# A change to a kernel

A Trainium2 kernel in raw Bass. Each change is traced through the code before it is run; then its result is given, and at the end why.

## The inputs

From the reference program:

~~~python
D_MODEL = 1024
BATCH = 1
SEQ = 512
DEPTH = 2
N_MIXERS = 2
N_POOL_LAYERS = (DEPTH + 1) // 2
N_SGU_LAYERS = DEPTH // 2
POOL_WINDOWS = (2, 4, 8, 16)
POOL_GROUPS = 4
POOL_WIDTH = D_MODEL
POOL_GROUP_DIM = POOL_WIDTH // POOL_GROUPS
SGU_CHUNK = 128
SGU_HEADS = 4
SGU_WIDTH = 2 * D_MODEL
SGU_HEAD_DIM = SGU_WIDTH // SGU_HEADS
N_EXPERTS = 64
TOP_K = 8
N_GROUPS = 8
TOPK_GROUPS = 4
EXPERT_DIM = D_MODEL // 4
SHARED_DIM = EXPERT_DIM
ROUTED_SCALE = 2.5
EXPERT_BLOCK = 128
DEEPNORM_ALPHA = (2 * DEPTH) ** 0.25
DEEPNORM_BETA = (8 * DEPTH) ** -0.25
LN_EPS = 1e-5
kernel_name = "hybrid_pool_sgu_moe_deepnorm"
_drawn_inputs = setup_inputs
def setup_inputs(seed: int = 0) -> dict:
    key = jax.random.key(seed)
    keys = iter(jax.random.split(key, 32))
    def nrm(shape, scale):
        return jax.random.normal(next(keys), shape, jnp.float32) * scale
    beta = DEEPNORM_BETA
    return {
        "x": nrm((BATCH, SEQ, D_MODEL), 1.0),
        "pool_w_in": nrm((N_POOL_LAYERS, D_MODEL, POOL_WIDTH), D_MODEL ** -0.5),
        "pool_w_grp": nrm((N_POOL_LAYERS, POOL_GROUPS, POOL_GROUP_DIM, POOL_GROUP_DIM), POOL_GROUP_DIM ** -0.5),
        "pool_scale": 1.0 + nrm((N_POOL_LAYERS, POOL_WIDTH), 0.1),
        "pool_w_out": nrm((N_POOL_LAYERS, POOL_WIDTH, D_MODEL), beta * POOL_WIDTH ** -0.5),
        "sgu_w_in": nrm((N_SGU_LAYERS, D_MODEL, 2 * SGU_WIDTH), D_MODEL ** -0.5),
        "sgu_b_in": nrm((N_SGU_LAYERS, 2 * SGU_WIDTH), 0.02),
        "sgu_ln_g": 1.0 + nrm((N_SGU_LAYERS, SGU_WIDTH), 0.1),
        "sgu_ln_b": nrm((N_SGU_LAYERS, SGU_WIDTH), 0.02),
        "sgu_w_s": nrm((N_SGU_LAYERS, SGU_HEADS, SGU_CHUNK, SGU_CHUNK), SGU_CHUNK ** -0.5),
        "sgu_b_s": 1.0 + nrm((N_SGU_LAYERS, SGU_HEADS, SGU_CHUNK), 0.1),
        "sgu_w_out": nrm((N_SGU_LAYERS, SGU_WIDTH, D_MODEL), beta * SGU_WIDTH ** -0.5),
        "ln_mix_g": 1.0 + nrm((DEPTH, D_MODEL), 0.1),
        "ln_mix_b": nrm((DEPTH, D_MODEL), 0.02),
        "moe_w_router": nrm((DEPTH, D_MODEL, N_EXPERTS), D_MODEL ** -0.5),
        "moe_router_bias": nrm((DEPTH, N_EXPERTS), 0.01),
        "moe_w_gate": nrm((DEPTH, N_EXPERTS, D_MODEL, EXPERT_DIM), D_MODEL ** -0.5),
        "moe_w_up": nrm((DEPTH, N_EXPERTS, D_MODEL, EXPERT_DIM), D_MODEL ** -0.5),
        "moe_w_down": nrm((DEPTH, N_EXPERTS, EXPERT_DIM, D_MODEL), beta * EXPERT_DIM ** -0.5),
        "moe_sh_gate": nrm((DEPTH, D_MODEL, SHARED_DIM), D_MODEL ** -0.5),
        "moe_sh_up": nrm((DEPTH, D_MODEL, SHARED_DIM), D_MODEL ** -0.5),
        "moe_sh_down": nrm((DEPTH, SHARED_DIM, D_MODEL), beta * SHARED_DIM ** -0.5),
        "ln_ffn_g": 1.0 + nrm((DEPTH, D_MODEL), 0.1),
        "ln_ffn_b": nrm((DEPTH, D_MODEL), 0.02),
    }
def setup_inputs(seed=0):
    import zlib
    import numpy as np
    out = dict(_drawn_inputs(seed))
    spreads = {}
    factors = {'sgu_b_in': 3.479, 'sgu_ln_b': 4.292}
    for name, (base, spread) in spreads.items():
        noise = np.random.default_rng([zlib.crc32(name.encode()), seed]).standard_normal(out[name].shape)
        drawn = base * np.exp(spread * noise) if base else spread * noise
        out[name] = __import__('jax').numpy.asarray(drawn.astype(out[name].dtype))
    for name, factor in factors.items():
        out[name] = (out[name] * factor).astype(out[name].dtype)
    return out
~~~

## The kernel

This version passes the check below. Parts that the changes do not touch are left out, as marked.

~~~python
from contextlib import ExitStack
import concourse.bass as bass
from concourse import mybir
ALU = mybir.AluOpType
ACT = mybir.ActivationFunctionType
AX = mybir.AxisListType
F32 = mybir.dt.float32
U32 = mybir.dt.uint32
I32 = mybir.dt.int32
P = 128
BANK = 512
CAP = 112
RING = 12
WAYS = 4
LATE = 8192
LN_EPS = 1e-5
ROUTED_SCALE = 2.5
WINDOWS = (2, 4, 8, 16)
def count(i, r, div=1, mul=1):
    return i * (mul // div) + mul * (r // div)
def wait(eng, sem, value):
    if isinstance(value, int) and value <= 0:
        return
    eng.wait_ge(sem, value)
def hybrid_trunk(nc, x, pool_w_in, pool_w_grp, pool_scale, pool_w_out, sgu_w_in, sgu_b_in, sgu_ln_g, sgu_ln_b,
                 sgu_w_s, sgu_b_s, sgu_w_out, ln_mix_g, ln_mix_b, moe_w_router, moe_router_bias, moe_w_gate,
                 moe_w_up, moe_w_down, moe_sh_gate, moe_sh_up, moe_sh_down, ln_ffn_g, ln_ffn_b, out):
    _, S, D = x.shape
    DEPTH, E, _, F = moe_w_gate.shape
    T = S // P
    K = D // P
    J = F // P
    TOP = 8
    NG = 8
    EG = E // NG
    TOPG = 4
    SW = sgu_w_in.shape[2] // 2
    KS = SW // P
    HEADS = sgu_w_s.shape[1]
    ALPHA = (2 * DEPTH) ** 0.25
    HALF = D // 2
    PASSES = -(-S // CAP)
    assert D == 1024 and S == 512 and F == 256 and E == 64 and SW == 2048 and RING == 3 * WAYS
    UNIT = 2 * D
    MIX_UNITS = (4 + 1 + 4 + 3, 8 + 8 + 8 + 3)
    MIX_BASE = (0, MIX_UNITS[0] + 3 * E)
    MOE_BASE = (MIX_UNITS[0], MIX_BASE[1] + MIX_UNITS[1])
    x1_dram = [nc.dram_tensor(f"mixed_rows_{l}", [S, D], F32, kind="Internal").ap() for l in range(DEPTH)]
    picked_dram = [nc.dram_tensor(f"picked_rows_{l}", [S * TOP, D], F32, kind="Internal").ap() for l in range(DEPTH)]
    with ExitStack() as ctx:
        def sb(name, shape, dt=F32):
            return ctx.enter_context(nc.sbuf_tensor(name, shape, dt))
        def sem(name):
            return ctx.enter_context(nc.semaphore(name))
        ps = [ctx.enter_context(nc.psum_tensor(f"ps{i}", [P, BANK], F32)) for i in range(8)]
# ... lines 56 to 59 left out
        before = sb("before", [P, P])
# ... lines 61 to 77 left out
        WORK = 18432
        work = sb("work", [P, WORK])
        def area(at, *dims):
            n = 1
            for d in dims:
                n *= d
            assert at + n <= WORK
            v = work[:, at:at + n]
            if len(dims) == 2:
                v = v.rearrange("p (a b) -> p a b", a=dims[0])
            if len(dims) == 3:
                v = v.rearrange("p (a b c) -> p a b c", a=dims[0], b=dims[1])
            return v, at + n
        gain_shift, end = area(0, 2, D)
        ZP = 16 + S
# ... lines 93 to 105 left out
        xg, at = area(end, 2, D)
# ... lines 107 to 117 left out
        scores, r_at = area(at, T, E)
# ... lines 119 to 142 left out
        dve_step = sem("dve_step")
        act_step = sem("act_step")
        out_stored = sem("out_stored")
        o_step = sem("o_step")
        pool_step = sem("pool_step")
        z_ps, z_sb, pooled_ok, grp_ps, grp_sb = map(sem, ("z_ps", "z_sb", "pooled_ok", "grp_ps", "grp_sb"))
        bias_in = [sem("bias_in0"), sem("bias_in1")]
        v_ps, v_add, v_sb, v_var, v_std, v_ok = map(sem, ("v_ps", "v_add", "v_sb", "v_var", "v_std", "v_ok"))
        ws_in, ws_cut, ws_ps, ws_ok, wsum_ps, wsum_ok = map(sem, ("ws_in", "ws_cut", "ws_ps", "ws_ok", "wsum_ps", "wsum_ok"))
        u_ps, u_sb, sp_ps, gated_ok = map(sem, ("u_ps", "u_sb", "sp_ps", "gated_ok"))
        names = ("mix_ps mix_res "
                 "x1_stored slots_ok logit_ps score_ok chosen_ok pos_ps table_ok zeroed shg_ps sh_sil_ok sh_h_ok shy_ps base_ok "
                 "onehot_ok idx_ps idx_ok gath0 gath1 t_ps xgt_a xgt_b h_ps silu_ok h_ok y_ps ya yb scat0 scat1 "
                 "rows0 rows1 rows2 rows3 rows_used "
                 "o_w o_onehot o_idx_ps o_idx o_gath o_t o_xgt_a o_xgt_b o_h o_silu o_hok o_y o_ya o_yb o_scat o_done").split()
        L = [{n: sem(f"{n}_{l}") for n in names} for l in range(DEPTH)]
        norm_var, norm_std, norm_done = map(sem, ("norm_var", "norm_std", "norm_done"))
        x_turned, xT_a, xT_b = map(sem, ("x_turned", "xT_a", "xT_b"))
        def landed_count(n):
            return 16 * (n // RING + 1)
        def expert_unit(l, i, r, k):
            n = MOE_BASE[l] + 3 * r + k
            return n % RING, i * 4 + landed_count(n)
        def gate_up_view(place):
            return ring[:, place, :].rearrange("p (c f) -> p c f", c=K)
        def down_view(place):
            return ring[:, place, :].rearrange("p (j d) -> p j d", j=J)
        block = ctx.enter_context(nc.Block())
        @block.sync
        def _(sp):
# ... lines 173 to 208 left out
            def load_expert(l, i, r):
                e = i + r
                for k, w in enumerate((moe_w_gate, moe_w_up, moe_w_down)):
                    place, _ = expert_unit(l, 0, r, k)
                    src = w[l, bass.ds(e, 1)].rearrange("o (p c) f -> p (o c f)", p=P)
                    sp.dma_start(ring[:, place, :], src).then_inc(landed[place], 16)
            for l in range(DEPTH):
# ... lines 216 to 231 left out
                with sp.Fori(1, E // WAYS) as body:
                    i = body * WAYS
                    for r in range(WAYS):
                        sp.wait_ge(s["h_ps"], count(i, r) - WAYS + 1)
                        sp.wait_ge(s["y_ps"], count(i, r) - WAYS + 1)
                        load_expert(l, i, r)
                sp.wait_ge(s["table_ok"], 2)
                n_most = sp.value_load(most_i[0:1, 0:1], min_val=0, max_val=S)
                with sp.If(n_most > CAP):
                    sp.wait_ge(s["y_ps"], E)
                    with sp.Fori(0, E) as e:
                        n_e = sp.value_load(counts_i[0:1, bass.ds(e, 1)], min_val=0, max_val=S)
                        with sp.If(n_e > CAP):
                            for k, w in enumerate((moe_w_gate, moe_w_up, moe_w_down)):
                                src = w[l, bass.ds(e, 1)].rearrange("o (p c) f -> p (o c f)", p=P)
                                sp.dma_start(ring[:, k, :], src).then_inc(s["o_w"], 16)
                            sp.wait_ge(s["o_y"], e * (PASSES - 1) + (PASSES - 1))
                            sp.sem_inc(o_step, 1)
                        with sp.Else():
                            sp.sem_inc(s["o_w"], 48)
                            sp.nop()
# ... lines 253 to 260 left out
        def _(pool):
# ... lines 262 to 277 left out
            gp.iota(tok_id[:, :], pattern=[[P, T]], base=-LATE, channel_multiplier=1,
                    allow_small_or_imprecise_dtypes=True).then_inc(consts, 1)
            gp.iota(tok_row[:, :], pattern=[[P * TOP, T]], base=-LATE, channel_multiplier=TOP,
                    allow_small_or_imprecise_dtypes=True).then_inc(consts, 1)
            gp.iota(edge, pattern=[[0, len(WINDOWS)], [1, 16]], base=1, channel_multiplier=0,
                    allow_small_or_imprecise_dtypes=True).then_inc(consts, 1)
            last_token = pool.to_reg(S - 1)
            last_row = pool.to_reg(S * TOP - 1)
            def load_gain_shift(g, b):
                pool.dma_start(gain_shift[:, 0, :], g.partition_broadcast(P)).then_inc(gain_in, 16)
                pool.dma_start(gain_shift[:, 1, :], b.partition_broadcast(P)).then_inc(gain_in, 16)
            def gather(s, i, r):
                e = count(i, r)
                pool.wait_ge(s["idx_ok"], e * 2 + 2)
                wait(pool, s["t_ps"], e - 1)
                b = r % 2
                pool.sem_inc(pool_step, 1)
                pool.indirect_dma_start(
                    out=xg[0:CAP, b, :], out_offset=None, in_=x1_dram[l][:, :],
                    in_offset=bass.IndirectOffsetOnAxis(ap=idx[r % 4][0:CAP, 0:1], axis=0),
                    bounds_check=last_token, oob_is_err=False).then_inc((s["gath0"], s["gath1"])[b], 16)
            def scatter(s, i, r):
                e = count(i, r)
                pool.wait_ge(s["ya"], e + 1)
                pool.wait_ge(s["yb"], e + 1)
                b = r % 2
                pool.sem_inc(pool_step, 1)
                pool.indirect_dma_start(
                    out=picked_dram[l][:, :],
                    out_offset=bass.IndirectOffsetOnAxis(ap=idx[r % 4][0:CAP, 1:2], axis=0),
                    in_=y_sb[0:CAP, b, :], in_offset=None,
                    bounds_check=last_row, oob_is_err=False).then_inc((s["scat0"], s["scat1"])[b], 16)
            for l in range(DEPTH):
# ... lines 311 to 329 left out
                for t in range(T):
                    pool.wait_ge(norm_done, 2 * l * T + t + 1)
                    pool.dma_start(x1_dram[l][t * P:(t + 1) * P, :], x_tok[:, t, :]).then_inc(s["x1_stored"], 16)
                load_gain_shift(ln_ffn_g[l], ln_ffn_b[l])
                gp.memset(xg[:, :, :], 0.0).then_inc(s["zeroed"], 1)
                gp.iota(slot_no, pattern=[[1, CAP]], base=0, channel_multiplier=0,
                        allow_small_or_imprecise_dtypes=True).then_inc(s["slots_ok"], 1)
                pool.wait_ge(s["zeroed"], 1)
                pool.wait_ge(s["x1_stored"], 16 * T)
                for i in range(-3, WAYS):
                    gather(s, 0, i + 3)
# ... lines 341 to 352 left out
                with pool.If(n_most > CAP):
                    pool.wait_ge(s["scat0"], 8 * E)
                    pool.wait_ge(s["scat1"], 8 * E)
                    with pool.Fori(0, E) as e:
                        n_e = pool.value_load(counts_i[0:1, bass.ds(e, 1)], min_val=0, max_val=S)
                        with pool.If(n_e > CAP):
                            for p in range(PASSES - 1):
                                q = e * (PASSES - 1) + p
                                pool.wait_ge(s["o_idx"], q * 2 + 2)
                                pool.sem_inc(pool_step, 1)
                                pool.indirect_dma_start(
                                    out=xg[0:CAP, 0, :], out_offset=None, in_=x1_dram[l][:, :],
                                    in_offset=bass.IndirectOffsetOnAxis(ap=idx[0][0:CAP, 0:1], axis=0),
                                    bounds_check=last_token, oob_is_err=False).then_inc(s["o_gath"], 16)
                                pool.wait_ge(s["o_ya"], q + 1)
                                pool.wait_ge(s["o_yb"], q + 1)
                                pool.sem_inc(pool_step, 1)
                                pool.indirect_dma_start(
                                    out=picked_dram[l][:, :],
                                    out_offset=bass.IndirectOffsetOnAxis(ap=idx[0][0:CAP, 1:2], axis=0),
                                    in_=y_sb[0:CAP, 0, :], in_offset=None,
                                    bounds_check=last_row, oob_is_err=False).then_inc(s["o_scat"], 16)
                                pool.wait_ge(s["o_scat"], q * 16 + 16)
                        with pool.Else():
                            pool.sem_inc(s["o_gath"], 16 * (PASSES - 1))
                            pool.sem_inc(s["o_scat"], 16 * (PASSES - 1))
                        pool.nop()
                with pool.Else():
                    pool.nop()
                pool.sem_inc(s["o_done"], 1)
        @block.scalar
        def _(act):
            sc = nc.scalar
            chain = [0]
            def link(ins):
                chain[0] += 1
                ins.then_inc(act_step, 1)
                act.wait_ge(act_step, chain[0])
# ... lines 391 to 399 left out
            SMALL_ALL = 16 * (5 + DEPTH)
            def turn(q):
                for t in range(T):
                    act.wait_ge(x_turned, q * T + t + 1)
                    sc.activation(xT[:, 0:4, t * P:(t + 1) * P],
                                  ps[4 + 2 * (t % 2)][:, :].rearrange("p (c n) -> p c n", c=4), ACT.Copy).then_inc(xT_a, 1)
            def norm(q, tiles=range(T)):
                for t in tiles:
                    act.wait_ge(norm_var, q * T + t + 1)
                    if q == 0 and t == 0:
                        act.wait_ge(consts, 11)
                    sc.activation(std[:, t:t + 1], mv[:, t, 1:2], ACT.Sqrt, bias=eps[:, 0:1]).then_inc(norm_std, 1)
            def silu(s, i, r):
                e = count(i, r)
                act.wait_ge(s["h_ps"], e + 1)
                wait(act, s["h_ok"], e - 1)
                sc.activation(sil[:, r % 2, :], ps[r % 2][:, 0:J * CAP], ACT.Silu).then_inc(s["silu_ok"], 1)
            def xgt_half(s, i, r):
                e = count(i, r)
                act.wait_ge(s["t_ps"], e + 1)
                wait(act, s["h_ps"], e - 1)
                sc.activation(xgT[:, r % 2, 0:4, :], ps[4][:, 0:4 * CAP].rearrange("p (c n) -> p c n", c=4),
                              ACT.Copy).then_inc(s["xgt_a"], 1)
            def y_half(s, i, r):
                e = count(i, r)
                act.wait_ge(s["y_ps"], e + 1)
                act.wait_ge(s["idx_ok"], e * 2 + 2)
                wait(act, (s["scat0"], s["scat1"])[r % 2], count(i, r, 2, 16))
                sc.activation(y_sb[0:CAP, r % 2, 0:HALF], ps[2][0:CAP, :], ACT.Copy,
                              scale=gate_col[r % 4][0:CAP, 0:1]).then_inc(s["ya"], 1)
            for l in range(DEPTH):
# ... lines 431 to 449 left out
                else:
# ... lines 451 to 459 left out
                    for j in range(KS):
                        if j == 1:
                            for t in range(T):
                                act.wait_ge(v_var, t + 1)
                                sc.activation(std[:, t:t + 1], mv[:, t, 1:2], ACT.Sqrt, bias=eps[:, 0:1]).then_inc(v_std, 1)
                        act.wait_ge(u_ps, j + 1)
                        if j == 0:
                            act.wait_ge(ws_ps, 1)
                        sc.activation(gT[:, j, :], ps[4 + j % 2][:, :], ACT.Gelu_apprx_tanh,
                                      bias=sgu_cols[:, 0, j:j + 1]).then_inc(u_sb, 1)
                norm(2 * l)
                turn(2 * l + 1)
                act.wait_ge(s["logit_ps"], 1)
                sc.activation(scores.rearrange("p t e -> p (t e)"), ps[6][:, 0:T * E], ACT.Sigmoid).then_inc(s["score_ok"], 1)
                act.wait_ge(s["shg_ps"], 1)
                for j in range(J):
                    sc.activation(sh_sil[:, j, :], ps[j][:, :], ACT.Silu).then_inc(s["sh_sil_ok"], 1)
                for i in range(-3, WAYS):
                    if i >= -1:
# ... lines 479 to 496 left out
                with act.If(n_most > CAP):
                    with act.Fori(0, E) as e:
                        n_e = act.value_load(counts_i[0:1, bass.ds(e, 1)], min_val=0, max_val=S)
                        with act.If(n_e > CAP):
                            for p in range(PASSES - 1):
                                q = e * (PASSES - 1) + p
                                act.wait_ge(s["o_t"], q + 1)
                                sc.activation(xgT[:, 0, 0:4, :], ps[4][:, 0:4 * CAP].rearrange("p (c n) -> p c n", c=4),
                                              ACT.Copy).then_inc(s["o_xgt_a"], 1)
                                act.wait_ge(s["o_h"], q + 1)
                                sc.activation(sil[:, 0, :], ps[0][:, 0:J * CAP], ACT.Silu).then_inc(s["o_silu"], 1)
                                act.wait_ge(s["o_y"], q + 1)
                                sc.activation(y_sb[0:CAP, 0, 0:HALF], ps[2][0:CAP, :], ACT.Copy,
                                              scale=gate_col[0][0:CAP, 0:1]).then_inc(s["o_ya"], 1)
                        with act.Else():
                            act.sem_inc(s["o_xgt_a"], PASSES - 1)
                            act.sem_inc(s["o_silu"], PASSES - 1)
                            act.sem_inc(s["o_ya"], PASSES - 1)
# ... lines 515 to 518 left out
                act.wait_ge(s["scat1"], 8 * E)
                act.wait_ge(s["o_done"], 1)
                picks = picked_dram[l].rearrange("(t p k) d -> t k p d", t=T, k=TOP)
                for n in range(T * TOP):
# ... lines 523 to 530 left out
        def _(dve):
            ve = nc.vector
            chain = [0]
            def link(ins):
                chain[0] += 1
                ins.then_inc(dve_step, 1)
                dve.wait_ge(dve_step, chain[0])
            def turn(q):
                for t in range(T):
                    dve.wait_ge(x_turned, q * T + t + 1)
                    ve.tensor_copy(xT[:, 4:8, t * P:(t + 1) * P],
                                   ps[5 + 2 * (t % 2)][:, :].rearrange("p (c n) -> p c n", c=4)).then_inc(xT_b, 1)
            def norm_stats(q, t):
                for h in range(2):
                    link(ve.bn_stats(stats[:, t, h, :], x_tok[:, t, h * HALF:(h + 1) * HALF]))
                ve.bn_aggr(mv[:, t, :], stats[:, t, 0:2, :].rearrange("p a b -> p (a b)")).then_inc(norm_var, 1)
            def norm_apply(q, t):
                dve.wait_ge(norm_std, q * T + t + 1)
                link(ve.reciprocal(rstd[:, t:t + 1], std[:, t:t + 1]))
                xt = x_tok[:, t, :]
                link(ve.tensor_scalar(xt, xt, mv[:, t, 0:1], rstd[:, t:t + 1], ALU.subtract, ALU.mult))
                if t == 0:
                    dve.wait_ge(gain_in, 32 * (q + 1))
                link(ve.tensor_tensor(xt, xt, gain_shift[:, 0, :], ALU.mult))
                ve.tensor_tensor(xt, xt, gain_shift[:, 1, :], ALU.add).then_inc(norm_done, 1)
            def onehot_of(s, i, r):
                e = count(i, r)
                wait(dve, s["idx_ps"], e - 1)
                ve.tensor_tensor(onehot[:, r % 2, :, :], slot_no.unsqueeze(1).to_broadcast([P, T, CAP]),
                                 posm[:, :, bass.ds(e, 1)].to_broadcast([P, T, CAP]), ALU.is_equal).then_inc(s["onehot_ok"], 1)
            def indices(s, i, r):
                e = count(i, r)
                dve.wait_ge(s["idx_ps"], e + 1)
                wait(dve, (s["scat0"], s["scat1"])[r % 2], count(i, r, 2, 16) - 16)
                wait(dve, s["ya"], e - 3)
                wait(dve, s["yb"], e - 3)
                ve.tensor_scalar(idx[r % 4][0:CAP, :], ps[6][0:CAP, 0:2], float(LATE), None, ALU.add).then_inc(s["idx_ok"], 1)
                ve.tensor_copy(gate_col[r % 4][0:CAP, :], ps[6][0:CAP, 2:3]).then_inc(s["idx_ok"], 1)
            def product(s, i, r):
                e = count(i, r)
                dve.wait_ge(s["silu_ok"], e + 1)
                wait(dve, s["y_ps"], e - 1)
                ve.tensor_tensor(hT[:, r % 2, :, :].rearrange("p j n -> p (j n)"), sil[:, r % 2, :],
                                 ps[r % 2][:, J * CAP:2 * J * CAP], ALU.mult).then_inc(s["h_ok"], 1)
            def xgt_half(s, i, r):
                e = count(i, r)
                dve.wait_ge(s["t_ps"], e + 1)
                wait(dve, s["h_ps"], e - 1)
                ve.tensor_copy(xgT[:, r % 2, 4:8, :],
                               ps[5][:, 0:4 * CAP].rearrange("p (c n) -> p c n", c=4)).then_inc(s["xgt_b"], 1)
            def y_half(s, i, r):
                e = count(i, r)
                dve.wait_ge(s["y_ps"], e + 1)
                wait(dve, (s["scat0"], s["scat1"])[r % 2], count(i, r, 2, 16))
                ve.tensor_scalar(y_sb[0:CAP, r % 2, HALF:D], ps[3][0:CAP, :], gate_col[r % 4][0:CAP, 0:1], None,
                                 ALU.mult).then_inc(s["yb"], 1)
            def route(l):
                s = L[l]
                dve.wait_ge(s["score_ok"], 1)
                link(ve.tensor_tensor(biased, scores, rb[:, l, :].unsqueeze(1).to_broadcast([P, T, E]), ALU.add))
                for t in range(T):
                    for g in range(NG):
                        m = ve.max(top2[:, t * NG + g, :], biased[:, t, g * EG:(g + 1) * EG])
                link(m)
                link(ve.tensor_tensor(gscore.rearrange("p t g -> p (t g)"), top2[:, :, 0], top2[:, :, 1], ALU.add))
                other = gscore.unsqueeze(2).to_broadcast([P, T, NG, NG])
                own = gscore.unsqueeze(3).to_broadcast([P, T, NG, NG])
                ve.tensor_tensor(g_gt, other, own, ALU.is_gt)
                link(ve.tensor_tensor(g_eq, other, own, ALU.is_equal))
                link(ve.tensor_tensor(g_eq, g_eq, lower[:, :, :].unsqueeze(1).to_broadcast([P, T, NG, NG]), ALU.mult))
                link(ve.tensor_tensor(g_gt, g_gt, g_eq, ALU.add))
                link(ve.tensor_reduce(g_rank, g_gt, axis=AX.X, op=ALU.add))
                link(ve.tensor_scalar(g_sel, g_rank, TOPG - 0.5, None, ALU.is_lt))
                link(ve.tensor_scalar(g_pen, g_sel, -1.0, 1e30, ALU.add, ALU.mult))
                by_group = masked.rearrange("p t (g k) -> p t g k", g=NG)
                link(ve.tensor_tensor(by_group, biased.rearrange("p t (g k) -> p t g k", g=NG),
                                      g_sel.unsqueeze(3).to_broadcast([P, T, NG, EG]), ALU.mult))
                link(ve.tensor_tensor(by_group, by_group, g_pen.unsqueeze(3).to_broadcast([P, T, NG, EG]), ALU.add))
                for t in range(T):
                    m = ve.max(top8[:, t, :], masked[:, t, :])
                link(m)
                for t in range(T):
                    m = ve.match_replace(taken[:, t, :], top8[:, t, :], masked[:, t, :], -3e38)
                link(m)
                link(ve.tensor_tensor(chosen, taken, masked, ALU.not_equal))
                link(ve.tensor_tensor(scores, scores, chosen, ALU.mult))
                link(ve.tensor_reduce(gsum, scores, axis=AX.X, op=ALU.add))
                link(ve.reciprocal(grec, gsum))
                link(ve.tensor_scalar(grec, grec, ROUTED_SCALE, None, ALU.mult))
                columns = table.rearrange("p t (e k) -> p t e k", k=3)
                link(ve.tensor_tensor(columns[:, :, :, 2], scores, grec.unsqueeze(2).to_broadcast([P, T, E]), ALU.mult))
                m = ve.tensor_copy(columns[:, :, :, 0], tok_id[:, :].unsqueeze(2).to_broadcast([P, T, E]))
                m.then_inc(s["chosen_ok"], 1)
                src, step = chosen, 1
                spare = [cum_a, cum_b]
                while step < E:
                    dst = spare[0]
                    ve.tensor_copy(dst[:, :, 0:step], src[:, :, 0:step])
                    link(ve.tensor_tensor(dst[:, :, step:], src[:, :, step:], src[:, :, 0:E - step], ALU.add))
                    src, step = dst, 2 * step
                    spare.reverse()
                dst = spare[0]
                link(ve.tensor_tensor(dst, src, chosen, ALU.subtract))
                link(ve.tensor_tensor(columns[:, :, :, 1], dst, tok_row[:, :].unsqueeze(2).to_broadcast([P, T, E]), ALU.add))
            def place_tokens(l):
                s = L[l]
                dve.wait_ge(s["pos_ps"], 1)
                flat = posm.rearrange("p t e -> p (t e)")
                link(ve.scalar_tensor_tensor(out=flat, in0=ps[6][:, 0:T * E], scalar=1.0,
                                             in1=chosen.rearrange("p t e -> p (t e)"), op0=ALU.add, op1=ALU.mult))
                link(ve.tensor_scalar(flat, flat, -1.0, None, ALU.add))
                link(ve.reduce_max(most, ps[6][:, T * E:(T + 1) * E], axis=AX.X))
                ve.tensor_copy(most_i[:, :], most).then_inc(s["table_ok"], 1)
                ve.tensor_copy(counts_i[:, :], ps[6][:, T * E:(T + 1) * E]).then_inc(s["table_ok"], 1)
            dve.wait_ge(consts, 11)
            link(ve.reciprocal(edge, edge))
# ... lines 647 to 649 left out
            for l in range(DEPTH):
# ... lines 651 to 713 left out
                for j in range(J):
                    dve.wait_ge(s["shg_ps"], 2)
                    dve.wait_ge(s["sh_sil_ok"], j + 1)
                    ve.tensor_tensor(sh_hT[:, j, :], sh_sil[:, j, :], ps[2 + j][:, :], ALU.mult).then_inc(s["sh_h_ok"], 1)
                place_tokens(l)
                dve.wait_ge(s["slots_ok"], 1)
                dve.wait_ge(s["x1_stored"], 16 * T)
                for t in range(T):
                    for h in range(2):
                        dve.wait_ge(s["shy_ps"], 2 * t + h + 1)
                        xt = x_tok[:, t, h * HALF:(h + 1) * HALF]
                        m = ve.scalar_tensor_tensor(out=xt, in0=xt, scalar=ALPHA, in1=ps[2 * (t % 2) + h][:, :],
                                                    op0=ALU.mult, op1=ALU.add)
                        m.then_inc(s["base_ok"], 1)
                for i in range(-3, WAYS):
                    onehot_of(s, 0, i + 3)
# ... lines 730 to 754 left out
                with dve.If(n_most > CAP):
# ... lines 756 to 758 left out
                    with dve.Fori(0, E) as e:
                        n_e = dve.value_load(counts_i[0:1, bass.ds(e, 1)], min_val=0, max_val=S)
                        with dve.If(n_e > CAP):
                            for p in range(PASSES - 1):
# ... lines 763 to 769 left out
                                ve.tensor_scalar(idx[0][0:CAP, :], ps[6][0:CAP, 0:2], float(LATE), None,
                                                 ALU.add).then_inc(s["o_idx"], 1)
                                ve.tensor_copy(gate_col[0][0:CAP, :], ps[6][0:CAP, 2:3]).then_inc(s["o_idx"], 1)
                                dve.wait_ge(s["o_t"], q + 1)
                                ve.tensor_copy(xgT[:, 0, 4:8, :],
                                               ps[5][:, 0:4 * CAP].rearrange("p (c n) -> p c n", c=4)).then_inc(s["o_xgt_b"], 1)
                                dve.wait_ge(s["o_silu"], q + 1)
                                ve.tensor_tensor(hT[:, 0, :, :].rearrange("p j n -> p (j n)"), sil[:, 0, :],
                                                 ps[0][:, J * CAP:2 * J * CAP], ALU.mult).then_inc(s["o_hok"], 1)
                                dve.wait_ge(s["o_y"], q + 1)
                                dve.wait_ge(s["o_idx"], q * 2 + 2)
                                ve.tensor_scalar(y_sb[0:CAP, 0, HALF:D], ps[3][0:CAP, :], gate_col[0][0:CAP, 0:1],
                                                 None, ALU.mult).then_inc(s["o_yb"], 1)
                                dve.wait_ge(s["o_scat"], q * 16 + 16)
                                dve.sem_inc(o_step, 1)
                        with dve.Else():
                            dve.sem_inc(s["o_onehot"], PASSES - 1)
                            dve.sem_inc(s["o_idx"], 2 * (PASSES - 1))
                            dve.sem_inc(s["o_xgt_b"], PASSES - 1)
                            dve.sem_inc(s["o_hok"], PASSES - 1)
                            dve.sem_inc(s["o_yb"], PASSES - 1)
                        dve.nop()
                with dve.Else():
                    dve.nop()
                dve.wait_ge(s["base_ok"], 2 * T)
                for t in range(T):
                    for k in range(TOP):
# ... lines 797 to 803 left out
        def _(pe):
            te = nc.tensor
            def turn(q):
                for t in range(T):
                    if q > 0:
                        pe.wait_ge(norm_done, (q - 1) * T + t + 1)
                    if t >= 2:
                        pe.wait_ge(xT_a, q * T + t - 1)
                        pe.wait_ge(xT_b, q * T + t - 1)
                    for c in range(K):
                        m = te.transpose(ps[4 + 2 * (t % 2) + c // 4][:, (c % 4) * P:(c % 4 + 1) * P],
                                         x_tok[:, t, bass.ds(c, P, step=K)], ident[:, :])
                    m.then_inc(x_turned, 1)
                pe.wait_ge(xT_a, q * T + T)
                pe.wait_ge(xT_b, q * T + T)
            def mixer_unit(l, m):
                n = MIX_BASE[l] + m
                pe.wait_ge(landed[n % RING], landed_count(n))
                return n % RING
            def token_list(s, i, r):
                e = count(i, r)
                pe.wait_ge(s["onehot_ok"], e + 1)
                wait(pe, s["idx_ok"], e * 2)
                for t in range(T):
                    m = te.matmul(ps[6][0:CAP, 0:3], onehot[:, r % 2, t, :], table[:, t, bass.ds(e * 3, 3)],
                                  start=(t == 0), stop=(t == T - 1))
                m.then_inc(s["idx_ps"], 1)
            def turn_rows(s, i, r):
                e = count(i, r)
                pe.wait_ge((s["gath0"], s["gath1"])[r % 2], count(i, r, 2, 16) + 16)
                wait(pe, s["xgt_a"], e)
                wait(pe, s["xgt_b"], e)
                for c in range(K):
                    m = te.transpose(ps[4 + c // 4][:, (c % 4) * CAP:(c % 4 + 1) * CAP],
                                     xg[0:CAP, r % 2, bass.ds(c, P, step=K)], ident[0:CAP, 0:CAP])
                m.then_inc(s["t_ps"], 1)
# ... lines 840 to 868 left out
            for l in range(DEPTH):
# ... lines 870 to 902 left out
                else:
# ... lines 904 to 920 left out
                    def spatial(j):
                        h = j * HEADS // KS
                        if j == 0:
                            pe.wait_ge(v_ok, T)
                            pe.wait_ge(wsum_ok, 1)
                        if j >= 2:
                            pe.wait_ge(gated_ok, j - 1)
                        for t in range(T):
                            m = te.matmul(ps[6 + j % 2][:, t * P:(t + 1) * P], v_tok[:, t, j * P:(j + 1) * P],
                                          wsT[:, h, :], start=True, stop=True)
                        m.then_inc(sp_ps, 1)
                    LAG = 4
# ... lines 933 to 962 left out
                    for c in range(K):
                        m = te.matmul(ps[6][:, t * E:(t + 1) * E], xT[:, c, t * P:(t + 1) * P], wr[:, l, c, :],
                                      start=(c == 0), stop=(c == K - 1))
                m.then_inc(s["logit_ps"], 1)
                pe.wait_ge(s["mix_res"], 2 * T)
                for k in range(2):
                    w = gate_up_view(mixer_unit(l, first + n_out + k))
                    for j in range(J):
                        for c in range(K):
                            m = te.matmul(ps[2 * k + j][:, :], w[:, c, bass.ds(j, P, step=J)], xT[:, c, :],
                                          start=(c == 0), stop=(c == K - 1))
                    m.then_inc(s["shg_ps"], 1)
                pe.wait_ge(s["score_ok"], 1)
                pe.wait_ge(s["chosen_ok"], 1)
                for t in range(T):
                    for b in range(t + 1):
                        te.matmul(ps[6][:, t * E:(t + 1) * E], before[:, :] if b == t else ones[:, :], chosen[:, b, :],
                                  start=(b == 0), stop=(b == t))
                for b in range(T):
                    m = te.matmul(ps[6][:, T * E:(T + 1) * E], ones[:, :], chosen[:, b, :], start=(b == 0), stop=(b == T - 1))
                m.then_inc(s["pos_ps"], 1)
                w = down_view(mixer_unit(l, first + n_out + 2))
                pe.wait_ge(s["sh_h_ok"], J)
                for t in range(T):
                    for h in range(2):
                        n = 2 * t + h
                        if n >= 4:
                            pe.wait_ge(s["base_ok"], n - 3)
                        for j in range(J):
                            m = te.matmul(ps[2 * (t % 2) + h][:, :], sh_hT[:, j, t * P:(t + 1) * P],
                                          w[:, j, h * HALF:(h + 1) * HALF], start=(j == 0), stop=(j == J - 1))
                        m.then_inc(s["shy_ps"], 1)
                pe.wait_ge(s["table_ok"], 2)
                pe.wait_ge(s["base_ok"], 2 * T)
# ... lines 997 to 1020 left out
                with pe.If(n_most > CAP):
                    with pe.Fori(0, E) as e:
                        n_e = pe.value_load(counts_i[0:1, bass.ds(e, 1)], min_val=0, max_val=S)
                        with pe.If(n_e > CAP):
                            pe.wait_ge(s["o_w"], e * 48 + 48)
                            for p in range(PASSES - 1):
                                q = e * (PASSES - 1) + p
                                pe.wait_ge(s["o_onehot"], q + 1)
                                for t in range(T):
                                    m = te.matmul(ps[6][0:CAP, 0:3], onehot[:, 0, t, :], table[:, t, bass.ds(e * 3, 3)],
                                                  start=(t == 0), stop=(t == T - 1))
                                m.then_inc(s["o_idx_ps"], 1)
                                pe.wait_ge(s["o_gath"], q * 16 + 16)
                                for c in range(K):
                                    m = te.transpose(ps[4 + c // 4][:, (c % 4) * CAP:(c % 4 + 1) * CAP],
                                                     xg[0:CAP, 0, bass.ds(c, P, step=K)], ident[0:CAP, 0:CAP])
                                m.then_inc(s["o_t"], 1)
                                pe.wait_ge(s["o_xgt_a"], q + 1)
                                pe.wait_ge(s["o_xgt_b"], q + 1)
                                for k in range(2):
                                    w = gate_up_view(k)
# ... lines 1042 to 1057 left out
                            pe.sem_inc(s["o_idx_ps"], PASSES - 1)
                            pe.sem_inc(s["o_t"], PASSES - 1)
                            pe.sem_inc(s["o_h"], PASSES - 1)
                            pe.sem_inc(s["o_y"], PASSES - 1)
# ... lines 1062 to 1064 left out
_INS = ["x", "pool_w_in", "pool_w_grp", "pool_scale", "pool_w_out", "sgu_w_in", "sgu_b_in", "sgu_ln_g", "sgu_ln_b",
        "sgu_w_s", "sgu_b_s", "sgu_w_out", "ln_mix_g", "ln_mix_b", "moe_w_router", "moe_router_bias", "moe_w_gate",
        "moe_w_up", "moe_w_down", "moe_sh_gate", "moe_sh_up", "moe_sh_down", "ln_ffn_g", "ln_ffn_b"]
def kernel(**inputs):
# ... lines 1069 to 1074 left out
    for name in _INS:
        a = _np.ascontiguousarray(inputs[name])
        arrays[f"in_{name}_dram"] = a
        args.append(nc.dram_tensor(f"in_{name}_dram", a.shape, _mybir.dt.from_np(a.dtype), kind="ExternalInput").ap())
    args.append(nc.dram_tensor("out_0_dram", tuple(inputs["x"].shape), _mybir.dt.float32, kind="ExternalOutput").ap())
# ... lines 1080 to 1083 left out
~~~

## The check

Each version is built for the chip and then run in the instruction-level simulator with its race detector on. The run must end, and the outputs must be finite and agree with the reference within bounds. A version can fail by a data race, a semaphore race, a deadlock, NaN or inf, wrong values, a read of memory that it has not written, or a refusal by the build. The simulator fills memory that was never written with NaN and refuses most reads of bytes that still belong to an earlier tile.

## Change 1, to the kernel above

~~~diff
--- before.py
+++ after.py
@@ -9,7 +9,7 @@
 I32 = mybir.dt.int32
 P = 128
 BANK = 512
-CAP = 112
+CAP = 80
 RING = 12
 WAYS = 4
 LATE = 8192
@@ -143,19 +143,20 @@
         dve_step = sem("dve_step")
         act_step = sem("act_step")
         out_stored = sem("out_stored")
-        o_step = sem("o_step")
-        pool_step = sem("pool_step")
+        carrier = sem("carrier")
         z_ps, z_sb, pooled_ok, grp_ps, grp_sb = map(sem, ("z_ps", "z_sb", "pooled_ok", "grp_ps", "grp_sb"))
         bias_in = [sem("bias_in0"), sem("bias_in1")]
         v_ps, v_add, v_sb, v_var, v_std, v_ok = map(sem, ("v_ps", "v_add", "v_sb", "v_var", "v_std", "v_ok"))
         ws_in, ws_cut, ws_ps, ws_ok, wsum_ps, wsum_ok = map(sem, ("ws_in", "ws_cut", "ws_ps", "ws_ok", "wsum_ps", "wsum_ok"))
         u_ps, u_sb, sp_ps, gated_ok = map(sem, ("u_ps", "u_sb", "sp_ps", "gated_ok"))
         names = ("mix_ps mix_res "
-                 "x1_stored slots_ok logit_ps score_ok chosen_ok pos_ps table_ok zeroed shg_ps sh_sil_ok sh_h_ok shy_ps base_ok "
+                 "x1_stored table_ok shg_ps sh_sil_ok sh_h_ok shy_ps base_ok "
                  "onehot_ok idx_ps idx_ok gath0 gath1 t_ps xgt_a xgt_b h_ps silu_ok h_ok y_ps ya yb scat0 scat1 "
                  "rows0 rows1 rows2 rows3 rows_used "
-                 "o_w o_onehot o_idx_ps o_idx o_gath o_t o_xgt_a o_xgt_b o_h o_silu o_hok o_y o_ya o_yb o_scat o_done").split()
+                 "o_w o_onehot o_idx_ps o_idx o_gath o_gathered o_t o_xgt_a o_xgt_b o_h o_silu o_hok o_y o_ya o_yb o_scat o_scattered o_done").split()
         L = [{n: sem(f"{n}_{l}") for n in names} for l in range(DEPTH)]
+        logit_ps, score_ok, chosen_ok, pos_ps, slots_ok, zeroed = map(
+            sem, ("logit_ps", "score_ok", "chosen_ok", "pos_ps", "slots_ok", "zeroed"))
         norm_var, norm_std, norm_done = map(sem, ("norm_var", "norm_std", "norm_done"))
         x_turned, xT_a, xT_b = map(sem, ("x_turned", "xT_a", "xT_b"))
         def landed_count(n):
@@ -246,7 +247,7 @@
                                 src = w[l, bass.ds(e, 1)].rearrange("o (p c) f -> p (o c f)", p=P)
                                 sp.dma_start(ring[:, k, :], src).then_inc(s["o_w"], 16)
                             sp.wait_ge(s["o_y"], e * (PASSES - 1) + (PASSES - 1))
-                            sp.sem_inc(o_step, 1)
+                            sp.sem_inc(carrier, 1)
                         with sp.Else():
                             sp.sem_inc(s["o_w"], 48)
                             sp.nop()
@@ -281,6 +282,7 @@
                     allow_small_or_imprecise_dtypes=True).then_inc(consts, 1)
             gp.iota(edge, pattern=[[0, len(WINDOWS)], [1, 16]], base=1, channel_multiplier=0,
                     allow_small_or_imprecise_dtypes=True).then_inc(consts, 1)
+            passed = pool.alloc_register("passed")
             last_token = pool.to_reg(S - 1)
             last_row = pool.to_reg(S * TOP - 1)
             def load_gain_shift(g, b):
@@ -291,7 +293,7 @@
                 pool.wait_ge(s["idx_ok"], e * 2 + 2)
                 wait(pool, s["t_ps"], e - 1)
                 b = r % 2
-                pool.sem_inc(pool_step, 1)
+                pool.sem_inc(carrier, 1)
                 pool.indirect_dma_start(
                     out=xg[0:CAP, b, :], out_offset=None, in_=x1_dram[l][:, :],
                     in_offset=bass.IndirectOffsetOnAxis(ap=idx[r % 4][0:CAP, 0:1], axis=0),
@@ -301,7 +303,7 @@
                 pool.wait_ge(s["ya"], e + 1)
                 pool.wait_ge(s["yb"], e + 1)
                 b = r % 2
-                pool.sem_inc(pool_step, 1)
+                pool.sem_inc(carrier, 1)
                 pool.indirect_dma_start(
                     out=picked_dram[l][:, :],
                     out_offset=bass.IndirectOffsetOnAxis(ap=idx[r % 4][0:CAP, 1:2], axis=0),
@@ -331,10 +333,10 @@
                     pool.wait_ge(norm_done, 2 * l * T + t + 1)
                     pool.dma_start(x1_dram[l][t * P:(t + 1) * P, :], x_tok[:, t, :]).then_inc(s["x1_stored"], 16)
                 load_gain_shift(ln_ffn_g[l], ln_ffn_b[l])
-                gp.memset(xg[:, :, :], 0.0).then_inc(s["zeroed"], 1)
+                gp.memset(xg[:, :, :], 0.0).then_inc(zeroed, 1)
                 gp.iota(slot_no, pattern=[[1, CAP]], base=0, channel_multiplier=0,
-                        allow_small_or_imprecise_dtypes=True).then_inc(s["slots_ok"], 1)
-                pool.wait_ge(s["zeroed"], 1)
+                        allow_small_or_imprecise_dtypes=True).then_inc(slots_ok, 1)
+                pool.wait_ge(zeroed, l + 1)
                 pool.wait_ge(s["x1_stored"], 16 * T)
                 for i in range(-3, WAYS):
                     gather(s, 0, i + 3)
@@ -353,29 +355,34 @@
                 with pool.If(n_most > CAP):
                     pool.wait_ge(s["scat0"], 8 * E)
                     pool.wait_ge(s["scat1"], 8 * E)
+                    pool.reg_mov(passed, 0)
                     with pool.Fori(0, E) as e:
                         n_e = pool.value_load(counts_i[0:1, bass.ds(e, 1)], min_val=0, max_val=S)
                         with pool.If(n_e > CAP):
                             for p in range(PASSES - 1):
                                 q = e * (PASSES - 1) + p
                                 pool.wait_ge(s["o_idx"], q * 2 + 2)
-                                pool.sem_inc(pool_step, 1)
+                                pool.sem_inc(carrier, 1)
                                 pool.indirect_dma_start(
                                     out=xg[0:CAP, 0, :], out_offset=None, in_=x1_dram[l][:, :],
                                     in_offset=bass.IndirectOffsetOnAxis(ap=idx[0][0:CAP, 0:1], axis=0),
                                     bounds_check=last_token, oob_is_err=False).then_inc(s["o_gath"], 16)
+                                pool.reg_add(passed, passed, 16)
+                                pool.wait_ge(s["o_gath"], pool.snap(passed))
+                                pool.sem_inc(s["o_gathered"], 1)
                                 pool.wait_ge(s["o_ya"], q + 1)
                                 pool.wait_ge(s["o_yb"], q + 1)
-                                pool.sem_inc(pool_step, 1)
+                                pool.sem_inc(carrier, 1)
                                 pool.indirect_dma_start(
                                     out=picked_dram[l][:, :],
                                     out_offset=bass.IndirectOffsetOnAxis(ap=idx[0][0:CAP, 1:2], axis=0),
                                     in_=y_sb[0:CAP, 0, :], in_offset=None,
                                     bounds_check=last_row, oob_is_err=False).then_inc(s["o_scat"], 16)
-                                pool.wait_ge(s["o_scat"], q * 16 + 16)
+                                pool.wait_ge(s["o_scat"], pool.snap(passed))
+                                pool.sem_inc(s["o_scattered"], 1)
                         with pool.Else():
-                            pool.sem_inc(s["o_gath"], 16 * (PASSES - 1))
-                            pool.sem_inc(s["o_scat"], 16 * (PASSES - 1))
+                            pool.sem_inc(s["o_gathered"], PASSES - 1)
+                            pool.sem_inc(s["o_scattered"], PASSES - 1)
                         pool.nop()
                 with pool.Else():
                     pool.nop()
@@ -469,8 +476,8 @@
                                       bias=sgu_cols[:, 0, j:j + 1]).then_inc(u_sb, 1)
                 norm(2 * l)
                 turn(2 * l + 1)
-                act.wait_ge(s["logit_ps"], 1)
-                sc.activation(scores.rearrange("p t e -> p (t e)"), ps[6][:, 0:T * E], ACT.Sigmoid).then_inc(s["score_ok"], 1)
+                act.wait_ge(logit_ps, l + 1)
+                sc.activation(scores.rearrange("p t e -> p (t e)"), ps[6][:, 0:T * E], ACT.Sigmoid).then_inc(score_ok, 1)
                 act.wait_ge(s["shg_ps"], 1)
                 for j in range(J):
                     sc.activation(sh_sil[:, j, :], ps[j][:, :], ACT.Silu).then_inc(s["sh_sil_ok"], 1)
@@ -586,7 +593,7 @@
                                  ALU.mult).then_inc(s["yb"], 1)
             def route(l):
                 s = L[l]
-                dve.wait_ge(s["score_ok"], 1)
+                dve.wait_ge(score_ok, l + 1)
                 link(ve.tensor_tensor(biased, scores, rb[:, l, :].unsqueeze(1).to_broadcast([P, T, E]), ALU.add))
                 for t in range(T):
                     for g in range(NG):
@@ -620,7 +627,7 @@
                 columns = table.rearrange("p t (e k) -> p t e k", k=3)
                 link(ve.tensor_tensor(columns[:, :, :, 2], scores, grec.unsqueeze(2).to_broadcast([P, T, E]), ALU.mult))
                 m = ve.tensor_copy(columns[:, :, :, 0], tok_id[:, :].unsqueeze(2).to_broadcast([P, T, E]))
-                m.then_inc(s["chosen_ok"], 1)
+                m.then_inc(chosen_ok, 1)
                 src, step = chosen, 1
                 spare = [cum_a, cum_b]
                 while step < E:
@@ -634,7 +641,7 @@
                 link(ve.tensor_tensor(columns[:, :, :, 1], dst, tok_row[:, :].unsqueeze(2).to_broadcast([P, T, E]), ALU.add))
             def place_tokens(l):
                 s = L[l]
-                dve.wait_ge(s["pos_ps"], 1)
+                dve.wait_ge(pos_ps, l + 1)
                 flat = posm.rearrange("p t e -> p (t e)")
                 link(ve.scalar_tensor_tensor(out=flat, in0=ps[6][:, 0:T * E], scalar=1.0,
                                              in1=chosen.rearrange("p t e -> p (t e)"), op0=ALU.add, op1=ALU.mult))
@@ -716,7 +723,7 @@
                     dve.wait_ge(s["sh_sil_ok"], j + 1)
                     ve.tensor_tensor(sh_hT[:, j, :], sh_sil[:, j, :], ps[2 + j][:, :], ALU.mult).then_inc(s["sh_h_ok"], 1)
                 place_tokens(l)
-                dve.wait_ge(s["slots_ok"], 1)
+                dve.wait_ge(slots_ok, l + 1)
                 dve.wait_ge(s["x1_stored"], 16 * T)
                 for t in range(T):
                     for h in range(2):
@@ -780,8 +787,8 @@
                                 dve.wait_ge(s["o_idx"], q * 2 + 2)
                                 ve.tensor_scalar(y_sb[0:CAP, 0, HALF:D], ps[3][0:CAP, :], gate_col[0][0:CAP, 0:1],
                                                  None, ALU.mult).then_inc(s["o_yb"], 1)
-                                dve.wait_ge(s["o_scat"], q * 16 + 16)
-                                dve.sem_inc(o_step, 1)
+                                dve.wait_ge(s["o_scattered"], q + 1)
+                                dve.sem_inc(carrier, 1)
                         with dve.Else():
                             dve.sem_inc(s["o_onehot"], PASSES - 1)
                             dve.sem_inc(s["o_idx"], 2 * (PASSES - 1))
@@ -963,7 +970,7 @@
                     for c in range(K):
                         m = te.matmul(ps[6][:, t * E:(t + 1) * E], xT[:, c, t * P:(t + 1) * P], wr[:, l, c, :],
                                       start=(c == 0), stop=(c == K - 1))
-                m.then_inc(s["logit_ps"], 1)
+                m.then_inc(logit_ps, 1)
                 pe.wait_ge(s["mix_res"], 2 * T)
                 for k in range(2):
                     w = gate_up_view(mixer_unit(l, first + n_out + k))
@@ -972,15 +979,15 @@
                             m = te.matmul(ps[2 * k + j][:, :], w[:, c, bass.ds(j, P, step=J)], xT[:, c, :],
                                           start=(c == 0), stop=(c == K - 1))
                     m.then_inc(s["shg_ps"], 1)
-                pe.wait_ge(s["score_ok"], 1)
-                pe.wait_ge(s["chosen_ok"], 1)
+                pe.wait_ge(score_ok, l + 1)
+                pe.wait_ge(chosen_ok, l + 1)
                 for t in range(T):
                     for b in range(t + 1):
                         te.matmul(ps[6][:, t * E:(t + 1) * E], before[:, :] if b == t else ones[:, :], chosen[:, b, :],
                                   start=(b == 0), stop=(b == t))
                 for b in range(T):
                     m = te.matmul(ps[6][:, T * E:(T + 1) * E], ones[:, :], chosen[:, b, :], start=(b == 0), stop=(b == T - 1))
-                m.then_inc(s["pos_ps"], 1)
+                m.then_inc(pos_ps, 1)
                 w = down_view(mixer_unit(l, first + n_out + 2))
                 pe.wait_ge(s["sh_h_ok"], J)
                 for t in range(T):
@@ -1030,7 +1037,7 @@
                                     m = te.matmul(ps[6][0:CAP, 0:3], onehot[:, 0, t, :], table[:, t, bass.ds(e * 3, 3)],
                                                   start=(t == 0), stop=(t == T - 1))
                                 m.then_inc(s["o_idx_ps"], 1)
-                                pe.wait_ge(s["o_gath"], q * 16 + 16)
+                                pe.wait_ge(s["o_gathered"], q + 1)
                                 for c in range(K):
                                     m = te.transpose(ps[4 + c // 4][:, (c % 4) * CAP:(c % 4 + 1) * CAP],
                                                      xg[0:CAP, 0, bass.ds(c, P, step=K)], ident[0:CAP, 0:CAP])
~~~

### Trace

1. The hunks, in order:
 - `CAP` goes from 112 to 80.
 - `o_step` and `pool_step` become `carrier`.
 - `logit_ps`, `score_ok`, `chosen_ok`, `pos_ps`, `slots_ok` and `zeroed` leave the per-layer table and become single semaphores. `o_gathered` and `o_scattered` join the table.
 - SP increments `carrier`.
 - Pool allocates the register `passed`, and `gather` and `scatter` increment `carrier`.
 - Pool's memset and iota use the single `zeroed` and `slots_ok`.
 - Pool's overflow loop waits on `o_gath` and `o_scat` through `pool.snap(passed)` and announces with `o_gathered` and `o_scattered`.
 - ACT, DVE and PE wait for `l + 1` on the merged names.
 - DVE waits on `o_scattered`; PE waits on `o_gathered`.

2. Shapes under `CAP = 80`. `PASSES = -(-512 // 80)` = 7, so 560 slots cover 512 tokens. It was 5, covering 560 as 5 x 112. The gate and up outputs take `2 * J * CAP` = 320 fp32 columns and a transposed half takes `4 * CAP` = 320, both under the 512 of a bank. Every `0:CAP` operand starts at partition 0, and `ident[0:CAP, 0:CAP]` shrinks with the rows it turns. The matmul writing `ps[6][0:CAP, 0:3]` starts with `start=(t == 0)`. The printed areas do not grow, and `xg` keeps `2 * D`. How the left-out areas alias cannot be read.

3. Does the smaller cap lose tokens? The mean load is 512 * 8 / 64 = 64 per expert, so loads over 80 are plausible and the overflow loops must be assumed to run. The main pass matches ranks 0 to 79 through `slot_no`. An empty slot sums to 0 and becomes 8192 after `float(LATE)`, above both bounds, and `oob_is_err=False` skips it. The six overflow passes cover ranks 80 to 559. The lines forming their one-hot are left out, so their shift is not established here. Unfilled `xg` rows hold zeros from the memset or older finite rows, so no unwritten bytes are turned.

4. Semaphore total. Twelve per-layer ones go, six single ones come, four per-layer ones come, and two step semaphores become one: a net change of -3. With a net of -3, the limit is not approached by this change.

5. `carrier` is incremented by SP, Pool and DVE with no full ordering among them. Is any wait exposed to that? No printed line waits on it, and neither `o_step` nor `pool_step` was waited on in printed lines. An increment there only gives the preceding wait an instruction, so no wait can be met by the wrong increment.

6. Merged semaphores across layers. For `l = 0`, ACT waits `logit_ps` at 1, and for `l = 1` at 2. PE increments once per layer. PE then waits `score_ok` at `l + 1`, so it cannot produce the second `logit_ps` before ACT used the first. `score_ok` reaches 2 only after `logit_ps` 2. DVE must have passed its wait at 1 by then, because PE passed `chosen_ok` 1, which DVE increments later in `route`. `pos_ps` 2 follows `chosen_ok` 2, raised by DVE after its layer 0 `place_tokens`. `slots_ok` 2 follows Pool's layer 1 `norm_done`, which DVE raises after layer 0. `zeroed` is awaited by Pool itself at 1, then 2. Each wait has one possible meeting increment.

7. Register arithmetic in Pool's overflow loop. `pool.reg_mov(passed, 0)` runs per layer, matching the fresh `o_gath_l` and `o_scat_l`. Take experts 0 and 1 under the cap and expert 2 over. At e = 0 and 1 the Else adds 6 each to `o_gathered` and `o_scattered`, reaching 12. At e = 2, p = 0, q = 12: `passed` = 16, one gather lands 16 in `o_gath`, and `o_gathered` becomes 13 = q + 1. The scatter lands 16, the same `passed` value fits, and `o_scattered` becomes 13. At p = 5, `passed` = 96 and the counts are 18. A later over-cap expert 63, if second, starts at q = 378: `passed` = 112 is the seventh DMA, and `o_gathered` reaches 379. The last pass gives 384 = 64 * 6. Both snaps follow the `reg_add`, so neither is a value frozen before the update. Whether the snaps exhaust registers is unstated.

8. Does an Else count still mix into a DMA semaphore? `o_gath` and `o_scat` are now raised by DMAs alone, each awaited before the next is issued. The Trainium skill's DMA page asks for a dedicated semaphore per DMA, zero at first use, awaited in multiples of 16; these two now fit. `o_w` does not: `sp.sem_inc(s["o_w"], 48)` may come before its first DMA. Can PE's `o_w >= e * 48 + 48` pass early? SP increments for skipped experts before it issues the three loads, and after them waits `o_y` at `e * 6 + 6`. PE raises that after using the weights. So for e = 2 the count is exactly 96 plus three loads of 16, and only all three make 144. The arithmetic closes; whether a tool rejects the mixed use on an SP queue is not stated, a residual doubt.

9. Visibility of the gathered rows. Pool waits the full 16, then `pool.sem_inc(s["o_gathered"], 1)`; PE waits `q + 1` before transposing `xg`. The increment follows the wait on Pool's sequencer, so it cannot announce bytes still in flight. For WAR on `xg`, the next gather follows `o_ya` q + 1, which follows `o_y`, hence PE's transposes.

10. Reuse of `idx[0]`, `gate_col[0]` and `y_sb`. DVE waits `o_scattered` q + 1 before the next pass, and Pool raised it after `o_scat` reached `passed`; the scatter has finished reading both. ACT reads `gate_col[0]` after `o_y`: DVE's two `o_idx` increments release the gather, then `o_gathered`, PE and `o_y`, so the write is complete. ACT's next `y_sb` write needs a later `o_y`, behind the next gather, behind the previous scatter's wait.

11. Cycle check for one pass: DVE one-hot, PE list, DVE `o_idx`, Pool gather, `o_gathered`, PE turn, copies, `o_h`, `o_silu`, `o_hok`, `o_y`, `o_ya`/`o_yb`, Pool scatter, `o_scattered`, DVE. No member needs a later one. In Else branches DVE, ACT, PE and SP may run ahead, but each semaphore has a single producer, and an over-cap expert stops each at its own count. No printed wait still expects the removed Else increments of `o_gath` or `o_scat`.

12. Final reads. ACT waits `scat0`, `scat1` and `o_done`. Pool raises `o_done` after awaiting every overflow scatter, so `picked_dram` is ordered.

13. Weighing. No printed line gives a certain failure. The riskiest new access is PE's read of `xg` in overflow, closed by `pool.wait_ge(s["o_gath"], pool.snap(passed))` before the `o_gathered` increment. Remaining doubts are the left-out overflow lines, area aliasing and mixed `o_w`. The forecast is a pass.

Verdict before the run: it passes the check (chance of passing: 66 in 100).

### Result

The version failed with a semaphore race.

~~~text
SemaphoreRace: Activation (I-1439) increments semaphore 187:o_ya_0 from 354 to 360 and is not ordered after PE (I-5531)'s wait for it >= 354, which can be met by Activation (I-1435) (incremented it to 354) and also by this update: on hardware the wait may pass after either.
~~~

## Trying a fix

`PASSES - 1` is 6, so the update of `o_ya_0` from 354 to 360 is ACT's Else increment for e = 59. I-1435 reached 354; the wait for 354 is PE's, in a left-out line, likely `q + 1` for e = 58, p = 5. There the last `y_sb` activation reaches 354 on completion. ACT then takes the next expert without awaiting it, so its sequencer can raise `o_ya` by 6 first, and the wait can pass on that amount. Pool's printed `o_ya` wait is exposed too. `CAP = 80` set it off, likely by making experts overflow. The Else increment must follow the activation's completion. ACT's own wait supplies that for every waiter. The printed SP, Pool and DVE loops already end on such waits.

~~~diff
--- before.py
+++ after.py
@@ -516,4 +516,6 @@
                                 sc.activation(y_sb[0:CAP, 0, 0:HALF], ps[2][0:CAP, :], ACT.Copy,
                                               scale=gate_col[0][0:CAP, 0:1]).then_inc(s["o_ya"], 1)
+                            act.wait_ge(s["o_ya"], e * (PASSES - 1) + (PASSES - 1))
+                            act.sem_inc(carrier, 1)
                         with act.Else():
                             act.sem_inc(s["o_xgt_a"], PASSES - 1)
~~~

After e = 58 ACT waits for 59 * 6 = 354 and only then reaches the Else that makes 360, so that increment follows all those PE's wait counted. ACT awaits only its own activation, so no cycle arises. `carrier` gains a fourth producer and still has no printed waiter; no semaphore is added. The chief risk is a similar gap in PE's left-out lines, where `o_y` could be raised by an Else before its last matmul completes. Chance of passing: 80 in 100.

The patched version passed the check.

The run confirms that the order added on ACT clears the race; it was not run on a chip. The patch cures the fault: `o_ya` rises past an expert only after its last activation completes. ACT gives up running on to the next expert while that activation is in flight. The place of PE's wait was guessed from left-out lines, and the run does not show it. Following the activation's completion is one safe order, not the only one: an Else increment ordered after the waits themselves would also be safe. `act.sem_inc(carrier, 1)` was not tested alone.

## Why change 1 failed

The Trainium skill's PSUM page gives the rule: a sequencer-only instruction waits for earlier ones to be dispatched, not completed. A chip could be harmed too: the scatter may read an unfinished `y_sb` (not run). The unguarded lines also stand in the passing kernel; there, likely no over-cap expert was followed by an under-cap one at 112 (counts not printed).

The trace in hindsight. Step 11 went wrong: "In Else branches DVE, ACT, PE and SP may run ahead, but each semaphore has a single producer". It took one producing engine for enough, but on ACT one increment is attached to an activation and the other is issued by the sequencer.

The printed code showed the gap. DVE ends its pass with `dve.wait_ge(s["o_scattered"], q + 1)` and `dve.sem_inc(carrier, 1)`, and SP waits `o_y` before its own; ACT ended on the activation. ACT's other two counts close: `o_xgt_a` is followed by the wait for `o_h`, and `o_silu` by the wait for `o_y`. Of ACT's three overflow counts, `o_ya` alone had nothing behind it.

Step 10's reuse of `gate_col[0]` rested silently on the same assumption for a last pass: DVE's next write follows `o_scattered`, which follows `o_ya`, and an early `o_ya` leaves ACT's read unordered. Step 9's order for `xg` still holds, because Pool's next gather also follows `o_yb`, which follows `o_y`. Step 3 rightly expected the overflow loops to run. The counts in steps 2, 4 and 7 recount correctly.

To carry over. When a sequencer increment follows an instruction-attached increment of the same semaphore, check that it is ordered after the waits that count the earlier one, or after the earlier one's completion, by a wait on that semaphore or on a count that follows it, or by an explicit drain. A single producing engine does not order the two.
